# A change to a kernel

A Trainium2 kernel in raw Bass. Each change is traced through the code before it is run; then its result is given, and at the end why.

## The inputs

From the reference program:

~~~python
D_MODEL = 1024
BATCH = 1
SEQ = 512
DEPTH = 1
GRID_W = 64
Q_BLOCK = 128
ROPE_THETA = 10000.0
EPS = 1e-6
H_A = 8
QK_NOPE = 64
QK_ROPE = 32
V_DIM_A = 64
Q_LORA = 256
KV_LORA = 128
H_B = 8
KV_B = 2
HD_B = 64
D_FF = 4 * D_MODEL
PLE_DIM = 256
IN_SPLITS = [Q_LORA, KV_LORA + QK_ROPE, H_B * HD_B, KV_B * HD_B, KV_B * HD_B, D_MODEL, D_MODEL]
D_IN = sum(IN_SPLITS)
DEPTH_2 = 2
N_A_LAYERS = DEPTH_2 // 2
N_B_LAYERS = DEPTH_2 - N_A_LAYERS
GDN_HEADS = 8
GDN_DK = 128
GDN_DV = 128
GDN_QK_WIDTH = GDN_HEADS * GDN_DK
GDN_V_WIDTH = GDN_HEADS * GDN_DV
GDN_CONV = 4
GDN_CHUNK = 64
GDN_IN_WIDTH = 2 * GDN_QK_WIDTH + 2 * GDN_V_WIDTH + 2 * GDN_HEADS
FOX_HEADS = 16
FOX_HD = 64
FOX_WIDTH = FOX_HEADS * FOX_HD
FOX_QBLOCK = 128
KV_WIDTH = 2 * FOX_WIDTH + FOX_HEADS
D_FF_2 = int(math.ceil(8 * D_MODEL / 3 / 256) * 256)
RMS_EPS = 1e-6
_drawn_inputs = setup_inputs
def setup_inputs(seed=0):
    out = dict(first_inputs(seed))
    for name, value in second_inputs(seed + 1).items():
        if name != "x":
            out[name + "_2"] = value
    return out
def setup_inputs(seed=0):
    import zlib
    import numpy as np
    out = dict(_drawn_inputs(seed))
    spreads = {}
    factors = {'g_mix': 4.895, 'g_qa': 8.0, 'g_kva': 5.612, 'g_qn': 8.0, 'g_kn': 8.0, 'g_ple': 25.83}
    for name, (base, spread) in spreads.items():
        noise = np.random.default_rng([zlib.crc32(name.encode()), seed]).standard_normal(out[name].shape)
        drawn = base * np.exp(spread * noise) if base else spread * noise
        out[name] = __import__('jax').numpy.asarray(drawn.astype(out[name].dtype))
    for name, factor in factors.items():
        out[name] = (out[name] * factor).astype(out[name].dtype)
    return out
~~~

## The kernel

This version passes the check below. Parts that the changes do not touch are left out, as marked.

~~~python
import math
import numpy as np
P = 128
T = 512
TT = T // P
D = 1024
DT = D // P
EPS = 1e-6
GRID_W = 64
ROPE_THETA = 10000.0
HEADS = 8
NOPE, ROPE, DV_A = 64, 32, 64
# ... lines 13 to 24 left out
FOX_HEADS, FOX_HD = 16, 64
# ... lines 26 to 88 left out
class Stage:
# ... lines 90 to 93 left out
    def sem(self, name):
        s = self.stack.enter_context(self.nc.semaphore(f"{self.label}_{name}"))
        self.sems.append(s)
        return s
    def sbuf(self, name, shape, dtype):
        if self.at is None:
            return self.stack.enter_context(self.nc.sbuf_tensor(f"{self.label}_{name}", shape, dtype))
        tensor = self.place(f"{self.label}_{name}", self.at, shape, dtype)
# ... lines 102 to 117 left out
class Weights:
    def __init__(self, nc, enter, plan, packed):
# ... lines 120 to 127 left out
        self.high_ready = enter(nc.semaphore("weights_high_ready"))
# ... lines 129 to 138 left out
        for _, segments in plan:
# ... lines 140 to 158 left out
    def end(self, name):
        names = [n for n, _ in self.plan]
        at = names.index(name)
# ... lines 162 to 165 left out
    def split_high(self, act, chunk):
# ... lines 167 to 174 left out
        self.nc.scalar.copy(self.high_of(chunk.first)[:, 0:width],
                            self.raw[:, chunk.slot, 0:width]).then_inc(self.high_ready, 1)
# ... lines 177 to 183 left out
    def split_low(self, pool, chunk):
# ... lines 185 to 187 left out
        pool.wait_ge(self.high_ready, chunk.number + 1)
# ... lines 189 to 192 left out
    def split_low_vector(self, dve, n):
# ... lines 194 to 196 left out
        dve.wait_ge(self.high_ready, n + 1)
# ... lines 198 to 219 left out
def weight_plan(w):
# ... lines 221 to 229 left out
    def pairs(matrix, turns, start=0):
# ... lines 231 to 256 left out
    def fox_tiles():
        keys = [cols(kv, DT, 256, fixed(256 * i)) for i in range(4)]
        forget = cols(kv, DT, 256, fixed(2 * D + FOX_HEADS - 256), 1)
        queries = [cols(w["fox_w_q_2"][0], DT, 256, fixed(256 * i)) for i in range(4)]
        values = [halves(kv, 512, fixed(D + 512 * side), half) for side in range(2) for half in range(2)]
        return keys[:2] + [forget] + keys[2:] + queries + values
    return [
# ... lines 264 to 267 left out
        ("gates", [pairs(w_in, 4, COL_GATES)]),
        ("merge", [(2, [cols(w["w_oa"][0], 4, 512, lambda i: i * 512, 4),
                        cols(w["w_ob"][0], 4, 512, lambda i: i * 512, 4)])]),
        ("mixer_out", [pairs(w["w_o"][0], 2)]),
        ("mlp", [once(*half_of_mlp(0), *half_of_mlp(1))]),
        ("ple", [once(cols(w["w_ple"][0], 2, D, lambda i: 0, DT)), pairs(w["w_ple_gate"][0], 2)]),
        ("gdn_in", [once(*gdn_tiles())]),
        ("gdn_out", [pairs(w["gdn_w_out_2"][0], 2)]),
        ("ffn0", swiglu(0)),
        ("fox_in", [once(*fox_tiles())]),
        ("fox_out", [pairs(w["fox_w_o_2"][0], 2)]),
        ("ffn1", swiglu(1)),
    ]
def pack_weights(plan):
    chunks, shapes = [], []
    for name, segments in plan:
        shapes.append((name, [(turns, [(kt, cols, count) for kt, cols, _, count in items]) for turns, items in segments]))
        for turns, items in segments:
            for i in range(turns):
                for kt, cols, part, _ in items:
# ... lines 288 to 302 left out
def build_program(nc, w, plan, constants, tables, out):
# ... lines 304 to 320 left out
    with ctx:
# ... lines 322 to 358 left out
        def front(gates, split, q_a, k_a, v_a, qk_b, v_b):
# ... lines 360 to 379 left out
            with stage("front", 152) as s:
# ... lines 381 to 399 left out
                with nc.Block() as block:
                    @block.sync
                    def _(sp):
# ... lines 403 to 414 left out
                    def _(pe):
# ... lines 416 to 520 left out
                    def _(act):
# ... lines 522 to 574 left out
                    def _(pool):
# ... lines 576 to 579 left out
                        for h in range(HEADS):
                            tile, buffer, _, _ = jobs[1 + h // 4]
# ... lines 582 to 587 left out
                    def _(dve):
# ... lines 589 to 616 left out
                                low(c0 + 1)
                        entry.mean_square(dve)
                        entry.inverse(dve)
                        low(c0 + 2)
                        dve.wait_ge(entry.factor_ready, 1)
                        evict(0, q_lat[:, 0, :])
                        evict(1, q_lat[:, 1, :])
                        evict(2, kv_lat[:])
                        dve.wait_ge(latent_squared, 2)
                        nc.vector.tensor_tensor(out=squares[:, 0, :], in0=squares[:, 0, :], in1=squares[:, 1, :], op=ALU.add).then_inc(latent_added, 1)
                        evict(3, k_pe[:])
                        low(c0 + 3)
                        evict(4, qk_b[:, 0, :])
                        dve.wait_ge(latent_summed, 1)
                        for tile, size in ((0, Q_LORA), (1, KV_LORA)):
                            at = slice(TT * tile, TT * (tile + 1))
                            nc.vector.tensor_scalar(latent_stat[:, 0, at], psum[:, 6, TT * (1 + tile):TT * (2 + tile)], 1.0 / size, EPS,
                                                    ALU.mult, ALU.add).then_inc(latent_mean, 1)
                        dve.wait_ge(latent_root, 1)
                        nc.vector.reciprocal(latent_stat[:, 2, :], latent_stat[:, 1, :]).then_inc(latent_inverted, 1)
                        evict(5, qk_b[:, 1, :])
                        low(c0 + 4)
                        for n in range(3):
                            source, tile_gain = (q_lat[:, n, :], gain("g_qa", n)) if n < 2 else (kv_lat[:], gain("g_kva"))
                            dve.wait_ge(latent_spread, n // 2 + 1)
                            nc.vector.scalar_tensor_tensor(out=ring[n], in0=source, scalar=tile_gain, in1=psum[:, 4 + n // 2, :],
                                                           op0=ALU.mult, op1=ALU.mult).then_inc(latent_scaled, 1)
                        for n in range(3):
                            parts = (q_split[:, 0, n, :], q_split[:, 1, n, :]) if n < 2 else (kv_split[:, 0, :], kv_split[:, 1, :])
                            dve.wait_ge(latent_high, n + 1)
                            nc.vector.tensor_tensor(out=parts[1], in0=ring[n], in1=parts[0].bitcast(f32),
                                                    op=ALU.subtract).then_inc(latent_low, 1)
                        evict(6, qk_b[:, 2, :])
                        evict(7, qk_b[:, 3, :])
                        low(latent_chunk)
                        dve.wait_ge(weights.products, 9)
                        for g, rows in enumerate((lower, upper)):
                            for half in (lower, upper):
                                last = nc.vector.tensor_tensor(out=qk_b[half, 4 + g, :], in0=psum[rows, 0, :], in1=factor[rows, :], op=ALU.mult)
                        last.then_inc(freed, 1)
                        dve.wait_ge(weights.products, 10)
                        nc.vector.tensor_tensor(out=values, in0=psum[:, 1, :], in1=factor[:], op=ALU.mult).then_inc(freed, 1)
                        low(latent_chunk + 1)
                        for n in range(Q_TILES):
                            bank = (first_q + n) % 4
                            dve.wait_ge(weights.products, first_q + n + 1)
                            if n < n_q:
                                for side, rows in enumerate((lower, upper)):
                                    last = nc.vector.tensor_scalar(q_a[0:NOPE, 2 * n + side, :], psum[rows, bank, :], DQ_A ** -0.5, None,
                                                                   ALU.mult)
                            else:
                                last = nc.vector.tensor_copy(q_rope[:, n - n_q, :], psum[:, bank, :])
                            last.then_inc(freed, 1)
                        dve.wait_ge(values_turned, 1)
                        nc.vector.tensor_copy(v_b[:], psum[:, 7, :].rearrange("p (j c) -> p j c", j=TT)).then_inc(values_read, 1)
                        dve.wait_ge(head_summed, 6)
                        nc.vector.tensor_scalar(head_stat[:, 0, :], psum[:, 6, 16:16 + 6 * TT * 2], 1.0 / HD_B, EPS,
                                                ALU.mult, ALU.add).then_inc(head_mean, 1)
                        for j in range(TT):
                            dve.wait_ge(weights.products, v_done(j))
                            nc.vector.tensor_copy(v_a[:, j, :], psum[:, (first_v + j) % 4, :]).then_inc(freed, 1)
                            if j == 2:
                                low(gate_chunk)
                        dve.wait_ge(head_root, 1)
                        nc.vector.reciprocal(head_stat[:, 2, :], head_stat[:, 1, :]).then_inc(head_inverted, 1)
                        low(gate_chunk + 1)
                        dve.wait_ge(table_in, 16)
                        dve.wait_ge(conv_in, 16)
                        for g in range(n_gates):
                            dve.wait_ge(weights.products, gate_done(g))
                            nc.vector.tensor_tensor(out=gates[:, g, :], in0=psum[:, (first_gate + g) % 4, :], in1=factor[:],
                                                    op=ALU.mult).then_inc(freed, 1)
                            for n in rotations.get(g, ()):
                                rope_tile(n)
                            if g in spreads:
                                n = spreads[g]
                                dve.wait_ge(head_spread, n + 1)
                                tile = qk_b[:, n, :]
                                nc.vector.scalar_tensor_tensor(out=tile, in0=tile, scalar=gain("g_qn" if n < 4 else "g_kn"),
                                                               in1=psum[:, 6 + n % 2, :], op0=ALU.mult, op1=ALU.mult).then_inc(normed, 1)
# ... lines 697 to 705 stand in the diff
                small = s.sbuf("small", [P, 3, units], f32)
                (scored, max_ready, exp_ready, inverted, normed, turned, turned_act, attended, high_ready,
                 stored) = [s.sem(n) for n in (
                    "scored", "max_ready", "exp_ready", "inverted", "normed", "turned", "turned_act", "attended",
                    "high_ready", "stored")]
                if forget:
                    identity_16 = s.sbuf("identity_16", [P, P], bf16)
                    bias_16 = s.sbuf("bias_16", [P, P], bf16)
                    bias_ready = s.sem("bias_ready")
# ... lines 715 to 721 stand in the diff
                    engine.wait_ge(turned_act, u + 1)
                with nc.Block() as block:
                    @block.tensor
                    def _(pe):
                        def score(step):
                            if step >= len(steps):
                                return
                            pair, qt = steps[step]
                            n = keys(qt)
                            for head in range(2):
                                u = 2 * step + head
                                if u >= 4:
                                    pe.wait_ge(max_ready if forget else exp_ready, u - 3)
                                query, key = pair.query(head, qt), pair.key(head, n)
                                last = nc.tensor.matmul(psum[:, u % 4, 0:n], query, key, start=True, stop=not forget)
                                if not forget:
                                    last.then_inc(scored, 1)
                            for head in range(2) if forget else ():
                                u = 2 * step + head
                                nc.tensor.matmul(psum[:, u % 4, n - P:n], identity_16[:], bias_16[:],
                                                 start=False, stop=True).then_inc(scored, 1)
                        def turn(u):
                            pe.wait_ge(normed, u + 1)
                            if u >= 2:
                                wait_copied(pe, u - 2)
                            for kt in range(blocks(u)):
                                last = nc.tensor.transpose(psum[:, 4 + u % 2, kt * P:(kt + 1) * P],
                                                           prob_tiles[:, u % 6, kt * P:(kt + 1) * P], identity)
# ... lines 750 to 757 stand in the diff
                            for kt in range(n):
                                for head in range(2):
                                    last = nc.tensor.matmul(
                                        psum[head * HD_B:(head + 1) * HD_B, result_bank(step), qt * P:(qt + 1) * P], pair.value(head, kt),
                                        prob_t[:, (2 * step + head) % 6, kt * P:(kt + 1) * P], start=kt == 0, stop=kt == n - 1)
                            last.then_inc(attended, 1)
                        if forget:
                            pe.wait_ge(bias_ready, 2)
                        score(0)
                        score(1)
                        for step in range(len(steps)):
                            score(step + 2)
                            turn(2 * step)
                            turn(2 * step + 1)
                            if step >= 1:
                                attend(step - 1)
                        attend(len(steps) - 1)
                    @block.vector
                    def _(dve):
                        def maximum(step):
                            if step >= len(steps):
                                return
                            pair, qt = steps[step]
                            n = keys(qt)
                            for head in range(2):
                                u = 2 * step + head
                                dve.wait_ge(scored, u + 1)
                                if forget:
                                    if u == 0:
                                        pair.wait_decay(dve)
                                    if u >= 4:
                                        dve.wait_ge(exp_ready, u - 3)
                                    nc.vector.tensor_tensor_reduce(
                                        out=decayed[:, u % 4, 0:n], in0=psum[:, u % 4, 0:n], in1=pair.decay(head, n), scale=-1.0,
                                        scalar=3.0e38, op0=ALU.add, op1=ALU.min, accum_out=small[:, 0, u:u + 1]).then_inc(max_ready, 1)
                                else:
                                    nc.vector.tensor_reduce(small[:, 0, u:u + 1], psum[:, u % 4, 0:n], AX.X, ALU.max,
# ... lines 795 to 802 stand in the diff
                        maximum(0)
                        maximum(1)
                        for step in range(len(steps)):
                            dve.wait_ge(exp_ready, 2 * step + 2)
                            nc.vector.reciprocal(small[:, 2, 2 * step:2 * step + 2],
                                                 small[:, 1, 2 * step:2 * step + 2]).then_inc(inverted, 1)
                            n = keys(steps[step][1])
                            dve.wait_ge(inverted, step + 1)
                            for u in (2 * step, 2 * step + 1):
                                nc.vector.tensor_scalar(prob_tiles[:, u % 6, 0:n], prob_tiles[:, u % 6, 0:n], small[:, 2, u:u + 1], None,
                                                        ALU.mult).then_inc(normed, 1)
# ... lines 814 to 819 stand in the diff
                        if forget:
                            nc.scalar.copy(identity_16[:], identity).then_inc(bias_ready, 1)
                            nc.scalar.copy(bias_16[:], constant("causal_bias")).then_inc(bias_ready, 1)
                        def exponent(step):
                            if step >= len(steps):
                                return
                            pair, qt = steps[step]
                            n = keys(qt)
                            for head in range(2):
                                u = 2 * step + head
                                act.wait_ge(max_ready, u + 1)
                                if u >= 6:
                                    act.wait_ge(turned, u - 5)
                                source = decayed[:, u % 4, 0:n] if forget else psum[:, u % 4, 0:n]
                                nc.scalar.activation(prob_tiles[:, u % 6, 0:n], source, ACT.Exp, bias=small[:, 0, u:u + 1],
                                                     scale=-1.0 if forget else 1.0,
# ... lines 836 to 842 stand in the diff
                        for step in range(len(steps)):
                            exponent(step + 1)
                            if step >= 2:
                                finish(step - 2)
                            n = keys(steps[step][1])
                            for u in (2 * step, 2 * step + 1):
                                act.wait_ge(turned, u + 1)
# ... lines 850 to 855 stand in the diff
                self.n, self.q, self.k, self.v, self.out = n, q, k, v, n
            def query(self, head, qt):
                return self.q[0:DQ_A, 2 * self.n + head, qt * P:(qt + 1) * P]
            def key(self, head, n):
                return self.k[0:DQ_A, 2 * self.n + head, 0:n]
            def value(self, head, kt):
                at = (2 * self.n + head) * DV_A
                return self.v[:, kt, at:at + DV_A]
        class GroupedPair:
            def __init__(self, n, qk, v):
                self.n, self.qk, self.v, self.out = n, qk, v, HEADS // 2 + n
            def query(self, head, qt):
                return self.qk[head * HD_B:(head + 1) * HD_B, self.n, qt * P:(qt + 1) * P]
            def key(self, head, n):
                return self.qk[head * HD_B:(head + 1) * HD_B, HEADS // 2 + self.n // 2, 0:n]
            def value(self, head, kt):
                at = self.n // 2 * HD_B
                return self.v[:, kt, at:at + HD_B]
        class ForgetPair:
            def __init__(self, n, q, k, v, minus_c, minus_c_in):
                self.n, self.q, self.k, self.v, self.out = n, q, k, v, n
                self.minus_c, self.minus_c_in = minus_c, minus_c_in
            def query(self, head, qt):
                return self.q[head * FOX_HD:(head + 1) * FOX_HD, self.n, qt * P:(qt + 1) * P]
            def key(self, head, n):
                return self.k[head * FOX_HD:(head + 1) * FOX_HD, self.n, 0:n]
            def value(self, head, kt):
                at = (2 * self.n + head) * FOX_HD
                return self.v[:, kt, at:at + FOX_HD]
            def decay(self, head, n):
                return self.minus_c[:, 2 * self.n + head, 0:n]
            def wait_decay(self, dve):
                dve.wait_ge(self.minus_c_in, 16 * FOX_HEADS)
        def whole_tile(chunk, m, bank, split):
            high, low = weights.parts(Chunk(chunk), DT)
            sl = slice(m * P, (m + 1) * P)
            for k in range(DT):
                last = product(psum[:, bank, :], (high[:, k, sl], low[:, k, sl]),
                               (split[:, 0, k, :], split[:, 1, k, :]), k == 0, k == DT - 1)
            last.then_inc(weights.products, 1)
        class NextEntry:
            def __init__(self, s, prefix, gain_at, split, factor, sum_bank, spread_bank, squares=None, root=True):
                self.gain_at, self.split, self.factor, self.squares, self.root_taken = gain_at, split, factor, squares, root
                self.sum_bank, self.spread_bank = sum_bank, spread_bank
                self.stat = s.sbuf(prefix + "_entry_stat", [P, 4, TT], f32)
                (self.high_done, self.low_done, self.summed, self.mean, self.rooted, self.inverted, self.spread,
                 self.factor_ready) = [s.sem(f"{prefix}_entry_{n}") for n in (
                    "high_done", "low_done", "summed", "mean", "rooted", "inverted", "spread", "factor_ready")]
                if squares is not None:
                    self.squared, self.accumulated = s.sem(prefix + "_entry_squared"), s.sem(prefix + "_entry_accumulated")
            def high(self, act, k):
                nc.scalar.activation(self.split[:, 0, k, :], x[:, k, :], ACT.Copy, scale=self.gain_at(k)).then_inc(self.high_done, 1)
            def low(self, dve, k):
                dve.wait_ge(self.high_done, k + 1)
                nc.vector.scalar_tensor_tensor(out=self.split[:, 1, k, :], in0=x[:, k, :], scalar=self.gain_at(k),
                                               in1=self.split[:, 0, k, :].bitcast(f32), op0=ALU.mult,
                                               op1=ALU.subtract).then_inc(self.low_done, 1)
            def square(self, act, k):
                ring = self.squares.shape[1]
                if k > ring:
                    act.wait_ge(self.accumulated, k - ring)
                target = square_sum[:] if k == 0 else self.squares[:, k % ring, :]
                nc.scalar.activation(target, x[:, k, :], ACT.Square).then_inc(self.squared, 1)
            def accumulate(self, dve, k):
                if k == 0:
                    return
                dve.wait_ge(self.squared, k + 1)
                if k >= 2:
                    dve.wait_ge(self.accumulated, k - 1)
                nc.vector.tensor_tensor(out=square_sum[:], in0=square_sum[:], in1=self.squares[:, k % self.squares.shape[1], :],
                                        op=ALU.add).then_inc(self.accumulated, 1)
            def first_chunks(self, pe, start, banks):
                lag = 1 if start + 1 in weights.apart else 4
                for i in range(DT + lag):
                    for c, k in ((0, i), (1, i - lag)):
                        if not 0 <= k < DT or 2 * c >= len(banks):
                            continue
                        if k == 0:
                            pe.wait_ge(weights.low_ready, start + c + 1)
                        high, low = weights.parts(Chunk(start + c), DT)
# ... lines 936 to 973 left out
        class Merge:
            def __init__(self, s, attended, gates, merged, part):
                self.attended, self.gates, self.merged, self.part, self.start = attended, gates, merged, part, weights.start["merge"]
                self.product_read, self.summed, self.high_ready, self.low_done = [
                    s.sem(f"merge_{n}") for n in ("product_read", "summed", "high_ready", "low_done")]
# ... lines 979 to 995 left out
            def scalar(self, act):
                weights.split_high(act, Chunk(self.start + 1))
                for i in range(2):
                    weights.split_high(act, Chunk(self.start + 2 * i + 2))
                    for m in range(4):
                        act.wait_ge(self.summed, 4 * i + m + 1)
                        nc.scalar.activation(self.merged[:, 0, 4 * i + m, :], self.part[:, 0, m, :], ACT.Copy,
                                             scale=0.5).then_inc(self.high_ready, 1)
                    weights.split_high(act, Chunk(self.start + 2 * i + 3))
            def vector(self, dve):
# ... lines 1006 to 1012 left out
                def low(i, m):
                    dve.wait_ge(self.high_ready, 4 * i + m + 1)
# ... lines 1015 to 1031 left out
        class MixerOut:
# ... lines 1033 to 1037 left out
            def tensor(self, pe):
# ... lines 1039 to 1042 left out
                for k in range(DT):
                    product_by_parts(pe, k, (0, 1), (high, low), (merged[:, 0, k, :], merged[:, 1, k, :]),
                                     self.merge.high_ready, self.merge.low_done)
# ... lines 1046 to 1071 left out
        class Mlp:
            half_tiles, half_chunks = 16, 8
            out_bank = (6, 7, 4, 5, 0, 1, 2, 3)
            def __init__(self, s, before, entry, following, embedding, hidden_high, hidden_low, rings):
# ... lines 1076 to 1079 left out
                self.rectified, self.squared, self.high_ready, self.hidden_ready, self.read, self.added = [s.sem(f"mlp_{n}") for n in (
                    "rectified", "squared", "high_ready", "hidden_ready", "read", "added")]
# ... lines 1082 to 1134 left out
            def scalar(self, act):
                weights.split_high(act, Chunk(self.start + 2))
                for half in range(2):
                    for i in range(self.half_tiles):
# ... lines 1139 to 1146 left out
                        nc.scalar.copy(self.hidden[0][:, i, :], self.square[:, i % 2, :]).then_inc(self.high_ready, 1)
# ... lines 1148 to 1162 left out
            def vector(self, dve):
# ... lines 1164 to 1177 left out
                for half in range(2):
                    for i in range(self.half_tiles):
# ... lines 1180 to 1185 left out
                        dve.wait_ge(self.high_ready, n + 1)
# ... lines 1187 to 1211 left out
        class Embedding:
            def __init__(self, s, p_tiles, p_split, kept):
                self.p_tiles, self.p_split, self.kept, self.start = p_tiles, p_split, kept, weights.start["ple"]
                self.p_in, self.high_ready, self.low_ready, self.read = [s.sem(f"p_{n}") for n in ("in", "high_ready", "low_ready", "read")]
            def sync(self, sp):
                sp.dma_start(self.p_tiles[:], w["p"]).then_inc(self.p_in, 16)
            def high(self, act):
                act.wait_ge(self.p_in, 16)
                for t in range(2):
                    nc.scalar.copy(self.p_split[:, 0, t, :], self.p_tiles[:, t, :]).then_inc(self.high_ready, 1)
            def low(self, dve):
                for t in range(2):
                    dve.wait_ge(self.high_ready, t + 1)
# ... lines 1225 to 1318 left out
        class FinalEntry:
            sum_bank, factor_bank, residual_bank = 6, 7, 6
            def __init__(self, s, first_split, split, scratch, residual_factor):
# ... lines 1322 to 1326 left out
                (self.gains_ready, self.first_high_done, self.first_low_done, self.squared, self.gain_squared, self.accumulated,
                 self.gain_accumulated, self.summed, self.steps, self.rooted, self.inverted, self.spread, self.factor_ready,
                 self.residual_spread, self.residual_ready, self.scaled, self.high_done, self.low_done) = [s.sem(f"final_{n}") for n in (
                    "gains_ready", "first_high_done", "first_low_done", "squared", "gain_squared", "accumulated", "gain_accumulated",
                    "summed", "steps", "rooted", "inverted", "spread", "factor_ready", "residual_spread", "residual_ready", "scaled",
# ... lines 1332 to 1377 left out
            def factors(self, dve):
# ... lines 1379 to 1381 left out
                nc.vector.tensor_scalar(mean, psum[:, self.sum_bank, 0:TT], 1.0 / D, EPS, ALU.mult, ALU.add).then_inc(self.steps, 1)
                dve.wait_ge(self.steps, 1)
                nc.vector.reciprocal(inverse, mean).then_inc(self.steps, 1)
                dve.wait_ge(self.steps, 2)
                nc.vector.scalar_tensor_tensor(out=ratio, in0=psum[:, self.sum_bank, TT:2 * TT], scalar=1.0 / D, in1=inverse,
                                               op0=ALU.mult, op1=ALU.mult).then_inc(self.steps, 1)
                dve.wait_ge(self.steps, 3)
                nc.vector.scalar_tensor_tensor(out=self.stat[:, 1, :], in0=ratio, scalar=EPS, in1=mean, op0=ALU.add,
                                               op1=ALU.mult).then_inc(self.steps, 1)
                dve.wait_ge(self.rooted, 1)
                nc.vector.reciprocal(inverted, self.stat[:, 4:6, :]).then_inc(self.inverted, 1)
            def roots(self, act):
                act.wait_ge(self.steps, 4)
# ... lines 1395 to 1430 left out
        class Closing:
            def __init__(self, s, prefix, gain_after, out_bank, last_tiles, ring, factor, following,
# ... lines 1433 to 1438 left out
                (self.squared, self.accumulated, self.saved, self.summed, self.mean, self.root, self.inverted) = [
                    s.sem(f"{prefix}_{n}") for n in (
                        "squared", "accumulated", "saved", "result_summed", "result_mean", "result_root", "result_inverted")]
                (self.spread, self.factor_copied, self.scaled_ready) = [
                    s.sem(f"{prefix}_{n}") for n in ("result_spread", "factor_copied", "scaled_ready")]
                self.added, self.next_squared, self.next_summed, self.part_summed, self.part_mean = [
                    s.sem(f"{prefix}_{n}") for n in ("added", "next_squared", "next_summed", "part_summed", "part_mean")]
# ... lines 1446 to 1537 left out
        class TokenClosing:
            def __init__(self, s, banks, last_tiles, floor, turned_x, end_gain, results, junk):
# ... lines 1540 to 1542 left out
                (self.gain_in, self.x_turned, self.x_kept, self.squared, self.total, self.mean, self.rooted, self.inverted, self.scaled,
                 self.first_added, self.second_added, self.stored) = [s.sem("end_" + n) for n in (
                    "gain_in", "x_turned", "x_kept", "squared", "total", "mean", "rooted", "inverted", "scaled", "first_added",
                    "second_added", "stored")]
# ... lines 1547 to 1558 left out
            def store(self, sp):
                for j in range(TT):
                    for half in range(2):
                        sp.wait_ge((self.first_added, self.second_added)[half], j + 1)
                        sp.dma_start(out[j, :, half * T:(half + 1) * T], self.results[:, 2 * j + half, :]).then_inc(self.stored, 16)
                sp.wait_ge(self.stored, 16 * 2 * TT)
# ... lines 1565 to 1662 left out
        class GatedFeedForward:
            def __init__(self, s, label, entry, before, closing, hidden, ring):
# ... lines 1665 to 1668 left out
                (self.gate_ready, self.tanh_ready, self.gated_ready, self.inner_ready, self.high_ready, self.hidden_ready) = [
                    s.sem(f"{label}_{n}") for n in (
                        "gate_ready", "tanh_ready", "gated_ready", "inner_ready", "high_ready", "hidden_ready")]
# ... lines 1672 to 1677 left out
            def tensor(self, pe):
# ... lines 1679 to 1685 left out
                for f in range(3, f_tiles):
# ... lines 1687 to 1691 left out
                    if self.by_tokens and f in self.turns:
# ... lines 1693 to 1695 left out
                        self.closing.turn_x(pe, self.turns.index(f))
# ... lines 1697 to 1722 left out
            def scalar(self, act):
# ... lines 1724 to 1728 left out
                for f in range(f_tiles):
# ... lines 1730 to 1734 left out
                    nc.scalar.copy(self.hidden[:, 0, f, :], self.inner[:, f % 2, :]).then_inc(self.high_ready, 1)
                    if f >= 1:
                        weights.split_high(act, Chunk(start + f + 3))
                    if self.by_tokens and f in self.turns:
                        self.closing.keep_x(act, self.turns.index(f))
# ... lines 1740 to 1747 left out
            def vector(self, dve):
# ... lines 1749 to 1756 left out
                for f in range(f_tiles):
# ... lines 1758 to 1774 left out
                    dve.wait_ge(self.high_ready, f + 1)
# ... lines 1776 to 1786 left out
        def copy_to(target, scale=None):
            def finish(bank, tile):
                if scale is None:
                    return nc.vector.tensor_copy(target[:, ds(tile, 1), :], psum[:, bank:bank + 1, :])
                return nc.vector.tensor_scalar(target[:, ds(tile, 1), :], psum[:, bank:bank + 1, :], scale, None, ALU.mult)
            return finish
        def gdn_project(ahead_of, split, qkv, z2, lower, columns, scratch, kept, spare, inverses):
            start = weights.start["gdn_in"]
            order = [GH + i for i in range(GH)] + [i for i in range(GH)] + [2 * GH + i for i in range(GH)]
            n_tiles = len(order)
# ... lines 1797 to 1812 left out
            with stage("gdn_in", 133) as s:
# ... lines 1814 to 1848 left out
                with nc.Block() as block:
                    @block.sync
                    def _(sp_):
# ... lines 1852 to 1904 left out
                    def _(pe):
# ... lines 1906 to 2006 left out
                    def _(act):
# ... lines 2008 to 2020 left out
                        for o in range(n_tiles):
                            tile = order[o]
# ... lines 2023 to 2033 left out
                            if 1 <= o <= GH or GH + 5 <= o < 2 * GH + 5:
                                i = o - 1 if o <= GH else o - 5
                                act.wait_ge(activated, i + 1)
                                nc.scalar.activation(squares_of(i), qkv[:, order[i], :], ACT.Square).then_inc(squared, 1)
# ... lines 2038 to 2065 left out
                    def _(pool):
# ... lines 2067 to 2080 left out
                    def _(dve):
# ... lines 2082 to 2174 left out
                        for o in range(n_tiles):
                            tile = order[o]
# ... lines 2177 to 2188 left out
                            for step in beside.get(o, ()):
# ... lines 2190 to 2225 left out
        class GdnChain:
            def __init__(self, s, qkv, z2, lower, columns, kept, spare, inverses, split):
                NH = TT * GH
                to_rows, _, _, _, inverse_in, rows_out = kept
# ... lines 2230 to 2668 left out
        class ForgetIn:
            def __init__(self, s, entry, before, query_gain, query_split, keys, queries, values, minus_c, minus_c_in, rows):
# ... lines 2671 to 2675 left out
                self.kept = nc.dram_tensor("minus_c_rows", (FOX_HEADS, T), f32, kind="Internal").ap()
# ... lines 2677 to 2869 left out
        kept = [nc.dram_tensor(name, shape, f32, kind="Internal").ap() for name, shape in (
            ("gdn_rows", (2, TT * GH, P)), ("gdn_blocks", (4, TT, GH, SOLVE, SOLVE)),
            ("gdn_inverse", (4, TT, GH, SOLVE, SOLVE)), ("gdn_inverse_t", (4, TT, GH, SOLVE, SOLVE)))]
        kept.append(enter(nc.semaphore("gdn_inverse_in")))
        kept.append(enter(nc.semaphore("gdn_rows_out")))
# ... lines 2875 to 2878 left out
        def projection(s, label, layer, entry, operand, before=None):
# ... lines 2880 to 2883 left out
        def feed_forward(s, layer, entry, before, following=None, next_chunk=None, next_squares=None):
# ... lines 2885 to 2896 left out
        with stage("mixed", 154) as s:
# ... lines 2898 to 2904 left out
            with nc.Block() as block:
                @block.tensor
                def _(pe):
# ... lines 2908 to 2912 left out
                def _(sp):
# ... lines 2914 to 2918 left out
                def _(pool):
                    chain.gpsimd(pool)
                @block.scalar
                def _(act):
# ... lines 2923 to 2927 left out
                def _(dve):
# ... lines 2929 to 2932 left out
        attention("fox", [ForgetPair(n, queries, keys, values, minus_c, minus_c_in) for n in range(FOX_HEADS // 2)],
                  split, forget=True, prob=ring[:, 0:6, :], decayed=decayed, at=0)
        with stage("last", 154) as s:
# ... lines 2936 to 2938 left out
            with nc.Block() as block:
                @block.sync
                def _(sp):
# ... lines 2942 to 2946 left out
                def _(pe):
# ... lines 2948 to 2950 left out
                def _(act):
# ... lines 2952 to 2954 left out
                def _(pool):
                    ffn.closing.gpsimd(pool)
                @block.vector
                def _(dve):
# ... lines 2959 to 2991 left out
~~~

## The check

Each version is built for the chip and then run in the instruction-level simulator with its race detector on. The run must end, and the outputs must be finite and agree with the reference within bounds. A version can fail by a data race, a semaphore race, a deadlock, NaN or inf, wrong values, a read of memory that it has not written, or a refusal by the build. The simulator fills memory that was never written with NaN and refuses most reads of bytes that still belong to an earlier tile.

## Change 1, to the kernel above

~~~diff
--- before.py
+++ after.py
@@ -697,9 +697,16 @@
                             if g % 2 and g < n_gates - 1:
                                 low(gate_chunk + g // 2 + 2)
         def attention(label, pairs, out_split, forget=False, prob=None, decayed=None, at=None):
-            steps = [(pair, qt) for pair in pairs for qt in range(TT)]
+            if forget:
+                order = [(2 * two + side, qt if side else TT - 1 - qt) for two in range(len(pairs) // 2)
+                         for qt in range(TT) for side in range(2)]
+            else:
+                order = [(n, qt) for n in range(len(pairs)) for qt in range(TT)]
+            steps = [(pairs[n], qt) for n, qt in order]
             units = 2 * len(steps)
-            last_of_pair = TT - 1
+            pair_at = [n for n, _ in order]
+            opens = {pair_at.index(n): n for n in range(len(pairs))}
+            closes = {len(order) - 1 - pair_at[::-1].index(n): n for n in range(len(pairs))}
             with stage(label, at) as s:
                 prob_tiles = prob if prob is not None else s.sbuf("prob", [P, 6, T], f32)
                 prob_t = s.sbuf("prob_t", [P, 6, T], f32)
@@ -715,7 +722,7 @@
                 def keys(qt):
                     return (qt + 1) * P if forget else T
                 def result_bank(step):
-                    return 6 + step // TT % 2
+                    return 6 + pair_at[step] % 2
                 def blocks(u):
                     return keys(steps[u // 2][1]) // P
                 def wait_copied(engine, u):
@@ -750,8 +757,8 @@
                             last.then_inc(turned, 1)
                         def attend(step):
                             pair, qt = steps[step]
-                            if qt == 0 and step >= 2 * TT:
-                                pe.wait_ge(stored, step // TT - 1)
+                            if opens.get(step, 0) >= 2:
+                                pe.wait_ge(stored, opens[step] - 1)
                             for head in range(2):
                                 wait_copied(pe, 2 * step + head)
                             n = keys(qt) // P
@@ -795,8 +802,8 @@
                                                             negate=True).then_inc(max_ready, 1)
                         def finish(step):
                             pair, qt = steps[step]
-                            if qt == last_of_pair:
-                                dve.wait_ge(high_ready, step // TT + 1)
+                            if step in closes:
+                                dve.wait_ge(high_ready, closes[step] + 1)
                                 nc.vector.tensor_tensor(out=out_split[:, 1, pair.out, :], in0=psum[:, result_bank(step), :],
                                                         in1=out_split[:, 0, pair.out, :].bitcast(f32),
                                                         op=ALU.subtract).then_inc(stored, 1)
@@ -814,6 +821,7 @@
                             maximum(step + 2)
                             if step >= 2:
                                 finish(step - 2)
+                        finish(len(steps) - 2)
                         finish(len(steps) - 1)
                     @block.scalar
                     def _(act):
@@ -836,7 +844,7 @@
                                                      accum_out=small[:, 1, u:u + 1]).then_inc(exp_ready, 1)
                         def finish(step):
                             pair, qt = steps[step]
-                            if qt == last_of_pair:
+                            if step in closes:
                                 act.wait_ge(attended, step + 1)
                                 nc.scalar.copy(out_split[:, 0, pair.out, :], psum[:, result_bank(step), :]).then_inc(high_ready, 1)
                         exponent(0)
@@ -850,6 +858,7 @@
                                 if step >= 3:
                                     act.wait_ge(attended, step - 2)
                                 nc.scalar.copy(prob_t[:, u % 6, 0:n], psum[:, 4 + u % 2, 0:n]).then_inc(turned_act, 1)
+                        finish(len(steps) - 2)
                         finish(len(steps) - 1)
         class LatentPair:
             def __init__(self, n, q, k, v):
~~~

### Trace

1. Hunks in order.
   - Hunk 1: for `forget`, `steps` becomes an interleaving of two pairs; `last_of_pair` is replaced by `pair_at`, `opens`, `closes`.
   - Hunk 2: `result_bank` uses `pair_at[step] % 2` (PSUM banks 6 and 7).
   - Hunk 3: `attend` waits on `stored` by `opens`.
   - Hunk 4: the vector `finish` uses `closes` for its `high_ready` wait.
   - Hunk 5: vector adds `finish(len(steps) - 2)`.
   - Hunk 6: the scalar `finish` uses `closes`.
   - Hunk 7: scalar adds `finish(len(steps) - 2)`.

2. The tables, by hand. The fox call has 8 pairs and TT = 4.
   - For `two` = 0 the order is (0,3), (1,0), (0,2), (1,1), (0,1), (1,2), (0,0), (1,3). All four query tiles of both pairs appear once.
   - There are 32 steps and 64 units, as before, so `small` keeps its shape.
   - `pair_at` is 0,1,0,1,0,1,0,1,2,3,...
   - `opens` is {0:0, 1:1, 8:2, 9:3, 16:4, 17:5, 24:6, 25:7}.
   - `closes` is {6:0, 7:1, 14:2, 15:3, 22:4, 23:5, 30:6, 31:7}: `len(order) - 1 - pair_at[::-1].index(6)` is 31 - 1 = 30.

3. The path without `forget`. Its order is the old nested order. `opens` is {0:0, 4:1, 8:2, ...} and `closes` is {3:0, 7:1, ...}, with `pair_at[step]` equal to `step // TT`. Thus the bank, the `stored` value and the `high_ready` value match the old formulas. The added `finish(len(steps) - 2)` finds no entry in `closes` and emits nothing. This path is the same program.

4. Result banks under interleaving. Do two pairs now accumulate into one bank? Pair 0 writes bank 6 and pair 1 bank 7; pairs 2 and 3 repeat this. Step 0 writes bank 6 columns 384:512, step 2 columns 256:384, and so on. Each `attend` opens with `start=kt == 0` and closes with `stop=kt == n - 1` before the next starts, so no group stays open across steps. A later start clears only written bits of its bank and quadrants, not data, as the Trainium skill's page on PSUM states. The two heads lie on partitions 0-63 and 64-127, thus in different quadrants, so their alternating starts do not clear each other. The four column blocks of a pair are all present when it closes.

5. Reuse of a result bank. Can step 8 overwrite pair 0 while it is being read? `attend(8)` has `opens[8]` = 2 and waits `stored` >= 1. The first `stored` increment is vector's `finish(6)`, with `closes[6]` = 0 and a wait for `high_ready` >= 1. That is the scalar copy of bank 6, which waits `attended` >= 7. So scalar read, vector read and PE overwrite are chained. `attend(9)` waits `stored` >= 2, meaning pair 1 from bank 7. Between them, the scalar copy of bank 7 waits `attended` >= 8; step 8 writes bank 6 only after pair 0 is stored, and step 9 cannot touch bank 7 before pair 1 is stored. The chain repeats at 16/17 (`stored` 3, 4) and 24/25 (5, 6). No PSUM access in banks 6 and 7 is left unordered.

6. Do the new waits close a cycle? At PE trip 9, `attend(8)` needs vector's `finish(6)`, which stands in vector trip 8 after `maximum(10)`.
   - `maximum(10)` needs `score(10)`, issued in PE trip 8; its `exp_ready` need is at most 18, from `exponent(8)` in scalar trip 7.
   - `finish(6)` needs scalar trip 8: `exponent(9)` needs `max_ready` up to 20, from vector trip 7, and then `attended` >= 7, from PE trip 7.
   All lie before PE trip 9's wait. At PE trip 10, `attend(9)` needs vector trip 9's `finish(7)`. `maximum(11)` there uses `score(11)` from PE trip 9. Scalar trip 9 runs `exponent(10)`, whose maxima are in vector trip 8, then waits `attended` >= 8 from PE trip 8. No cycle arises, and later pairs repeat with the same offsets.

7. Are steps 30 and 31 both finished? Inside the loops `finish(step - 2)` reaches only 29. Pair 6 closes at 30, so the added call is needed. Scalar waits `attended` >= 31, given by `attend(30)` in PE trip 31; that needs `turned_act` up to 62, from scalar trip 30. It then waits for 32 from the final `attend`. That one needs copies up to 64, emitted in scalar trip 31 before the two finishes. Vector then waits `high_ready` 7 and 8 in order. Each closing is emitted exactly once, eight in all.

8. Varying widths. Step 0 is now 512 wide and step 1 is 128 wide. Could a wide read meet bytes from a narrow step? For one `u`, `score`, `maximum`, `exponent`, the normalising multiply, `turn`, the copy and `attend` all take width from `steps[u // 2]`. The bias product hits `n - P:n`, which is query tile `qt`'s diagonal block whatever the order; its `start=False` adds to columns just written by the start of the same bank. At u = 0 that is 0:512 then 384:512; at u = 2 both are 0:128. Every byte read is written in its own step.

9. Rings at the changed widths.
   - Score banks `u % 4`: PE waits `max_ready` >= u - 3, the reader of unit u - 4.
   - `decayed`: vector waits `exp_ready` >= u - 3.
   - `prob_tiles[u % 6]`: scalar waits `turned` >= u - 5, covering unit u - 6.
   - Turn banks: `wait_copied(pe, u - 2)`.
   - `prob_t`: scalar waits `attended` >= step - 2, so step - 3 is finished.
   These count units, not widths, and unit numbering is unchanged.

10. First reads. Step 0 reads keys 0:512 and step 1 already reads pair 1. Is its decay present? `pair.wait_decay(dve)` at u = 0 waits `16 * FOX_HEADS` = 256, the total for 16 transfers, before any decay read. The skill's DMA page says the full increment means landed. Keys, queries and values come from the "mixed" stage, whose block closes before this attention call; the writers' lines are left out.

11. Output tiles. Both finishes use `pair.out` of the closing step, equal to n for `ForgetPair`. Tiles 0 to 7 are each written by scalar and then, after `high_ready`, by vector. Placement of `split` against the operands is left out. Pair n's tile is still written only after its own last `attend`, and pairs close in index order. Early writing over another pair's operands is not introduced by the printed lines.

12. Operands keep their engines, shapes and dtypes, and no buffer grows. All uses of `last_of_pair` are replaced. The riskiest access is step 8's write into bank 6; `pe.wait_ge(stored, opens[step] - 1)` closes it, and the two extra finishes close the tail. Attention order does not alter any sum, since each query tile is independent. The forecast is a pass, with residual doubt only in the unseen placement lines.

Verdict before the run: it passes the check (chance of passing: 95 in 100).

### Result

The version passed the check.

## Why change 1 passed

A near version deadlocked:

~~~text
DeadlockException: Deadlock detected!
simulate(): machine quiescent with 6 timeline(s) still parked — deadlock:
  Core 0: DVE is stuck at I-14372 (TensorTensor, kernel.py:807): fox_high_ready (Sem213) is 7 and must be >= 8. Everything found on this core that adds to it has run; ACT I-14762 (TensorCopy, kernel.py:848) is the last in program order.
  Core 0: SP is stuck at I-14773 (EventSemaphore): barrier_Pool_Activation_PE_DVE_SP_release (Sem97) is 0 and must be >= 1. PL I-14776 (EventSemaphore, just before kernel.py:115) would add 4, but comes 1 instruction after I-14775, where PL is stuck; 3 more instructions would add to it.
[cut]
~~~

From that version to this one:

~~~diff
--- before.py
+++ after.py
@@ -822,4 +822,5 @@
                             if step >= 2:
                                 finish(step - 2)
+                        finish(len(steps) - 2)
                         finish(len(steps) - 1)
                     @block.scalar
@@ -858,4 +859,5 @@
                                     act.wait_ge(attended, step - 2)
                                 nc.scalar.copy(prob_t[:, u % 6, 0:n], psum[:, 4 + u % 2, 0:n]).then_inc(turned_act, 1)
+                        finish(len(steps) - 2)
                         finish(len(steps) - 1)
         class LatentPair:
~~~

The interleaved order makes two pairs close on the last two steps: for `two` = 3, `closes` holds {30: 6, 31: 7}. Inside the loops `finish(step - 2)` reaches only step 29, so before the change to the tail only `finish(len(steps) - 1)`, step 31, followed. In the old nested order step 30 closed nothing, so one tail call was enough.

The added `finish(len(steps) - 2)` on the scalar and vector engines emits step 30's close. The scalar copy then brings `high_ready` to 7, step 31's to 8.

The near version lacks both lines. Its scalar engine makes seven closing copies, for pairs 0 to 5 and 7, so the count ends at 7. The vector's step 31 waits `closes[step] + 1` = 8. The message says exactly this: `fox_high_ready` "is 7 and must be >= 8", and everything that adds to it has run. The barrier wait on SP is likely a consequence, since the vector engine cannot reach the block's end.

The rule comes from the code and the message: a wait for pair number + 1 needs one increment per pair, so every entry of `closes` must be reached by a `finish` call on both engines.

On a chip. No chip run of this version is shown, and a pass in the simulator leaves that open.

The trace in hindsight. The forecast was right. Step 7 decided it: it found that the loops stop at 29, that pair 6 closes at 30, and that "the added call is needed"; the near version's count of 7 against 8 confirms it. Steps 2, 5 and 6 recount correctly: `closes` ends {30: 6, 31: 7}, and `attend(8)` waits `stored` >= 1, met by `finish(6)` in vector trip 8. Steps 10 and 11 rested partly on left-out lines, for the writers of keys and queries and for the placement of `split`; the pass settles both doubts for the simulator.

To carry over. When a loop's iteration order is changed and a delayed `finish(step - 2)` trails it, list which of the last steps now carry work and check that the tail calls reach each one on every engine whose semaphore count depends on it.
